# A change to a kernel

A Trainium2 kernel in Tile. Each change is traced through the code before it is run; then its result is given, and at the end why.

## The inputs

From the reference program:

~~~python
D_MODEL = 1024
BATCH = 1
SEQ = 256
DEPTH = 1
GRID_W = 64
CTX_LEN = 256
MIX_WIDTH = D_MODEL // 2
HEAD_DIM = 64
GQA_HEADS = MIX_WIDTH // HEAD_DIM
GQA_KV_HEADS = GQA_HEADS // 4
NA_HEADS = MIX_WIDTH // HEAD_DIM
NA_WIN_ROWS = 8
NA_WIN_COLS = 16
FOURIER_WIDTH = MIX_WIDTH
FOURIER_GROUPS = 4
FOURIER_GROUP_DIM = FOURIER_WIDTH // FOURIER_GROUPS
CONV_WIDTH = MIX_WIDTH
CONV_KERNEL = 31
N_BRANCHES = 4
N_EXPERTS = 16
N_EXPERT_GROUPS = 4
EXPERTS_PER_GROUP = N_EXPERTS // N_EXPERT_GROUPS
TOP_K = 2
EXPERT_FF = D_MODEL // 2
Q_BLOCK = 128
ROPE_THETA = 10000.0
EPS = 1e-6
ATTN_SCALE = HEAD_DIM ** -0.5
GQA_Q_WIDTH = GQA_HEADS * HEAD_DIM
GQA_KV_WIDTH = GQA_KV_HEADS * HEAD_DIM
NA_WIDTH = NA_HEADS * HEAD_DIM
PROJ_SIZES = (GQA_Q_WIDTH, GQA_KV_WIDTH, GQA_KV_WIDTH, NA_WIDTH, NA_WIDTH, NA_WIDTH,
              FOURIER_WIDTH, 2 * CONV_WIDTH, N_BRANCHES * D_MODEL)
PROJ_SPLITS = tuple(int(v) for v in np.cumsum(PROJ_SIZES)[:-1])
def setup_inputs(seed: int = 0) -> dict:
    key = jax.random.key(seed)
    ks = jax.random.split(key, 22)
    D = D_MODEL
    def nrm(k, shape, std):
        return jax.random.normal(k, shape, jnp.float32) * std
    return {
        "x": nrm(ks[0], (BATCH, SEQ, D), 1.0),
        "c": nrm(ks[1], (BATCH, D), 1.0),
        "ctx": nrm(ks[2], (BATCH, CTX_LEN, D), 1.0),
        "c_ctx": nrm(ks[3], (D,), 1.0),
        "w_mod": nrm(ks[4], (DEPTH, D, 6 * D), 0.5 * D ** -0.5),
        "b_mod": nrm(ks[5], (DEPTH, 6 * D), 0.02),
        "norm1_g": 1.0 + nrm(ks[6], (DEPTH, D), 0.02),
        "norm2_g": 1.0 + nrm(ks[7], (DEPTH, D), 0.02),
        "w_in": nrm(ks[8], (DEPTH, D, IN_WIDTH), D ** -0.5),
        "q_norm_g": 1.0 + nrm(ks[9], (DEPTH, HEAD_DIM), 0.02),
        "k_norm_g": 1.0 + nrm(ks[10], (DEPTH, HEAD_DIM), 0.02),
        "na_rpb": nrm(ks[11], (DEPTH, NA_HEADS, 2 * NA_WIN_ROWS - 1, 2 * NA_WIN_COLS - 1), 0.02),
        "conv_w": nrm(ks[12], (DEPTH, CONV_KERNEL, CONV_WIDTH), CONV_KERNEL ** -0.5),
        "conv_b": nrm(ks[13], (DEPTH, CONV_WIDTH), 0.01),
        "conv_norm_g": 1.0 + nrm(ks[14], (DEPTH, CONV_WIDTH), 0.02),
        "w_branch": nrm(ks[15], (DEPTH, N_BRANCHES, MIX_WIDTH, D), MIX_WIDTH ** -0.5),
        "w_out": nrm(ks[16], (DEPTH, D, D), D ** -0.5),
        "w_router": nrm(ks[17], (D, N_EXPERTS), D ** -0.5),
        "router_bias": nrm(ks[18], (N_EXPERTS,), 0.01),
        "w_expert_gu": nrm(ks[19], (DEPTH, N_EXPERTS, D, 2 * EXPERT_FF), D ** -0.5),
        "w_expert_down": nrm(ks[20], (DEPTH, N_EXPERTS, EXPERT_FF, D), EXPERT_FF ** -0.5),
        "final_norm_g": 1.0 + nrm(ks[21], (D,), 0.02),
    }
def setup_inputs(seed=0):
    import zlib
    import numpy as np
    out = dict(_drawn_inputs(seed))
    spreads = {}
    factors = {'norm1_g': 5.516,
     'q_norm_g': 5.938,
     'k_norm_g': 8.0,
     'na_rpb': 64.0,
     'conv_b': 28.343,
     'conv_norm_g': 38.879,
     'final_norm_g': 7.511,
     'norm2_g': 7.797,
     'router_bias': 3.606}
    for name, (base, spread) in spreads.items():
        noise = np.random.default_rng([zlib.crc32(name.encode()), seed]).standard_normal(out[name].shape)
        drawn = base * np.exp(spread * noise) if base else spread * noise
        out[name] = __import__('jax').numpy.asarray(drawn.astype(out[name].dtype))
    for name, factor in factors.items():
        out[name] = (out[name] * factor).astype(out[name].dtype)
    return out
~~~

## The kernel

This version passes the check below. Parts that the changes do not touch are left out, as marked.

~~~python
from contextlib import ExitStack
import numpy as np
import concourse.bass as bass
import concourse.tile as tile
from concourse import mybir
from concourse._compat import with_exitstack
F32 = mybir.dt.float32
F32R = mybir.dt.float32r
I32 = mybir.dt.int32
BF16 = mybir.dt.bfloat16
AF = mybir.ActivationFunctionType
ALU = mybir.AluOpType
AX = mybir.AxisListType
ET = mybir.EngineType
PSUM = bass.MemoryType.PSUM
P = 128
D = 1024
S = 256
NK = D // P
NT = S // P
HD = 64
NH = 8
MIX = 512
IN_W = 7936
NE = 16
FF = 512
CAP = 64
KC = 31
EPS = 1e-6
GRID_W = 64
NEG = -1.0e30
_PK = {}
# ... lines 33 to 40 left out
PKW = _off
@with_exitstack
def mixer_moe(ctx: ExitStack, tc: tile.TileContext, A, out, dbg=None):
    nc = tc.nc
    V, SC, G, PE = nc.vector, nc.scalar, nc.gpsimd, nc.tensor
    def dump(name, ap):
        if dbg is not None and name in dbg:
            nc.gpsimd.dma_start(dbg[name], ap)
    N_W, N_H = 4, 9
    cp = ctx.enter_context(tc.tile_pool(name="cp", bufs=1))
    small = ctx.enter_context(tc.tile_pool(name="small", bufs=4))
    wp = ctx.enter_context(tc.tile_pool(name="wp", bufs=N_W))
    hp = ctx.enter_context(tc.tile_pool(name="hp", bufs=N_H))
    banks = {}
    def set_banks(stack, name, **n):
        banks["pool"] = stack.enter_context(tc.tile_pool(name=name, bufs=1, space=PSUM))
        banks["n"] = n
    def pt(tag, name):
        return banks["pool"].tile([P, 512], F32, tag=tag, bufs=banks["n"][tag], name=name)
    def mm_t(name):
        return pt("mm", name)
    def sc_t(name):
        return pt("sc", name)
    def tr_t(name):
        return pt("tr", name)
    def o_t(name):
        return pt("o", name)
    pk = cp.tile([P, PKW], F32, name="pk")
    nc.scalar.dma_start(pk, A["pk"])
    def pks(n):
        o, w = _PK[n]
        return pk[:, o : o + w]
# ... lines 73 to 75 left out
    xs = cp.tile([P, NT, D], F32, name="xs")
    nc.scalar.dma_start(xs, A["x"].rearrange("(t p) d -> p t d", p=P))
    g1c = cp.tile([P, NK], F32, name="g1c")
    a1 = cp.tile([P, NK, 2], F32, name="a1")
    sh1 = cp.tile([P, NK, 2], F32, name="sh1")
    a2 = cp.tile([P, NK], F32, name="a2")
    sh2 = cp.tile([P, NK], F32, name="sh2")
    crow = cp.tile([P, NE], F32, name="crow")
    G2 = [cp.tile([P, 512], F32, name=f"G2_{i}") for i in range(2)]
    def rstd_of(dst, ssum, n, cols):
        G.tensor_scalar(dst, ssum, 1.0 / n, EPS, op0=ALU.mult, op1=ALU.add)
        G.tensor_tensor(dst, dst, mhalf[:, 0:1].to_broadcast([P, cols]) if cols > 2 else mhalf[:, :cols], op=ALU.pow)
    rp = ctx.enter_context(tc.tile_pool(name="rp", bufs=1))
    ident16 = rp.tile([P, P], BF16, name="ident16")
# ... lines 90 to 92 left out
    hl = phase_a.enter_context(tc.tile_pool(name="hl", bufs=6))
    mp = phase_a.enter_context(tc.tile_pool(name="mp", bufs=1))
    wr2 = mp.tile([P, NK, NE], F32, name="wr2")
    tri16 = mp.tile([P, P], BF16, name="tri16")
    ones16 = mp.tile([P, P], BF16, name="ones16")
    G.tensor_copy(tri16, pks("tri"))
    G.tensor_copy(ones16, ones)
    def big(name, dt=F32):
        return hp.tile([P, 2048], dt, tag="h", name=name)
    def t4(name, shape):
        n = int(np.prod(shape[1:]))
        t = mp.tile([P, 1152], F32, tag="t4", bufs=4, name=name)[:, :n]
        return t if len(shape) == 2 else t.rearrange("p (a b) -> p a b", a=shape[1])
    def t2(name, shape=(P, 512)):
        t = mp.tile([P, 512], F32, tag="t2", bufs=7, name=name)
        if len(shape) == 2:
            return t
        if len(shape) == 3:
            return t.rearrange("p (a b) -> p a b", a=shape[1])
        return t.rearrange("p (a b c) -> p a b c", a=shape[1], b=shape[2])
    cc = pks("cc").rearrange("p (k r) -> p k r", r=2)
    cth = small.tile([P, NK, 2], F32, name="cth", tag="cth", bufs=1)
    SC.activation(cth, cc, AF.Tanh, scale=0.5)
    csil = mp.tile([P, NK, 32], F32, name="csil")
    V.memset(csil, 0.0)
    V.scalar_tensor_tensor(cth, cth, 1.0, cc, op0=ALU.add, op1=ALU.mult)
    V.tensor_scalar_mul(csil[:, :, 0:2], cth, 0.5)
    bm = pks("bm").rearrange("p (s j b) -> p s j b", s=3, j=4)
    def mod_set(s, out):
        acc = pt("md", f"mod{s}")
        for k in range(NK):
            wm = wp.tile([P, 2048], F32, tag="w", name=f"wm{s}_{k}")
            nc.sync.dma_start(wm, A["w_mod"][k * P : (k + 1) * P, 2048 * s : 2048 * (s + 1)])
            for j in range(4):
                PE.matmul(acc[32 * j : 32 * j + 32, :], csil[:, k, :], wm[:, 512 * j : 512 * (j + 1)],
                          start=(k == 0), stop=(k == NK - 1))
            yield
        m = t2(f"m{s}")
        for h in range(2):
            (V.tensor_copy if h else SC.copy)(m[:, 256 * h : 256 * h + 256], acc[:, 256 * h : 256 * h + 256])
        t = tr_t(f"mt_{s}")
        for b in range(4):
            PE.transpose(t[:, 128 * b : 128 * (b + 1)], m[:, 128 * b : 128 * (b + 1)], ident)
        mt = small.tile([P, 4, 4, 2], F32, name=f"mc_{s}", tag="mc", bufs=2)
        V.tensor_tensor(mt.rearrange("p j b r -> p b j r"), t.rearrange("p (b j r) -> p b j r", b=4, j=4)[:, :, :, 0:2],
                        bm[:, s].rearrange("p j b -> p b j").unsqueeze(3).to_broadcast([P, 4, 4, 2]), op=ALU.add)
        out.append(mt)
    def mod_vec(i, dst):
        acc = mp.tile([P, D], F32, name=f"acc{i}", tag="macc", bufs=1)
        for k2 in range(NK // 2):
            wm = wp.tile([P, 2, D], F32, tag="w", name=f"wv{i}_{k2}")
            nc.sync.dma_start(wm, A["w_mod"][2 * P * k2 : 2 * P * (k2 + 1), D * i : D * (i + 1)]
                              .rearrange("(k p) n -> p k n", p=P))
            for k in (2 * k2, 2 * k2 + 1):
                for j in range(2):
                    s = slice(512 * j, 512 * j + 512)
                    if k == 0:
                        V.tensor_scalar_mul(acc[:, s], wm[:, k % 2, s], csil[:, k, 0:1])
                    else:
                        V.scalar_tensor_tensor(acc[:, s], wm[:, k % 2, s], csil[:, k, 0:1], acc[:, s],
                                               op0=ALU.mult, op1=ALU.add)
                yield
        t = pt("md", f"mt_{i}")
        for b in range(NK):
            PE.matmul(t[:, 2 * b : 2 * b + 2], acc[:, P * b : P * (b + 1)], ones[:, 0:2], start=True, stop=True)
        V.tensor_tensor(dst, t[:, : 2 * NK].rearrange("p (b r) -> p b r", r=2)[:, :, 0],
                        pks("bm")[:, NK * i : NK * (i + 1)], op=ALU.add)
    def row_of(t, col, m=P):
        for b in range(4):
            PE.matmul(t[:, P * b : P * (b + 1)], col[:, b : b + 1].to_broadcast([P, m]), ident, start=True, stop=True)
    def turned_norm(src, dst, xT, name):
        ssum = small.tile([P, NT], F32, name=f"ss{name}", tag="ss")
        for t in range(NT):
            SC.activation(xT[:, 1024 * t : 1024 * (t + 1)], src[:, t, :], AF.Square, accum_out=ssum[:, t : t + 1])
        rstd = small.tile([P, NT], F32, name=f"rs{name}", tag="rs")
        rstd_of(rstd, ssum, D, NT)
        for t in range(NT):
            V.tensor_scalar_mul(dst[:, t, :], src[:, t, :], rstd[:, t : t + 1])
        for kk in range(4):
            tp = tr_t(f"xtr{name}{kk}")
            for k2 in range(2):
                for t in range(NT):
                    PE.transpose(tp[:, 256 * k2 + 128 * t : 256 * k2 + 128 * (t + 1)],
                                 dst[:, t, (2 * kk + k2) * P : (2 * kk + k2 + 1) * P], ident)
            (SC.copy if kk % 2 else V.tensor_copy)(xT[:, 512 * kk : 512 * (kk + 1)], tp)
        return xT.rearrange("p (k t) -> p k t", k=NK)
    H = []
    def modulated(xT, r, name):
        hi = big(f"hhi{name}", F32R).rearrange("p (k t) -> p k t", k=NK)
        lo = big(f"hlo{name}", F32R).rearrange("p (k t) -> p k t", k=NK)
        for k in range(NK):
            f = xT[:, k, :]
# ... lines 185 to 202 left out
    def side_work():
        for every, first, steps, g in list(aside):
            if n_prod[0] >= first and n_prod[0] % every == 0:
                for _ in range(steps):
                    if next(g, "end") == "end":
                        aside[:] = [a for a in aside if a[3] is not g]
                        break
    def stream(src, kt, name, sub=V.tensor_tensor):
        raw = wp.tile([P, 2048], F32, tag="w", name=f"w_{name}")
        n = 2048 // kt
        nc.sync.dma_start(raw.rearrange("p (k n) -> p k n", k=kt), src.rearrange("(k p) n -> p k n", p=P))
        ws = []
        for q in range(2):
            s = slice(1024 * q, 1024 * (q + 1))
            w = [hl.tile([P, 1024], F32R, tag="hl", name=f"w{c}_{name}{q}") for c in "hl"]
            SC.copy(w[0], raw[:, s])
            sub(w[1], raw[:, s], w[0].bitcast(F32), op=ALU.subtract)
            ws.append([v.rearrange("p (k n) -> p k n", n=n) for v in w])
        return ws
    def product(src, kt, targets, name, ws=None):
        ws = ws or stream(src, kt, name)
        for dst, f in targets:
            for k in range(kt):
                w = ws[2 * k // kt]
                for wi, xi in ((0, 0), (0, 1), (1, 0)):
                    a, b = f(k, w[wi][:, k % (kt // 2), :], xi)
                    PE.matmul(dst, a, b, start=(k == 0 and wi + xi == 0), stop=(k == kt - 1 and wi == 1))
        n_prod[0] += 1
        side_work()
    def tok_major(X, t):
        return lambda k, w, xi: (X[xi][:, k, 128 * t : 128 * (t + 1)], w)
    def ch_major(X, ct):
        return lambda k, w, xi: (w[:, 128 * ct : 128 * (ct + 1)], X[xi][:, k, :])
    def in_cols(c0, name, kind, rs=(0,), ws=None):
        accs = [mm_t(f"{name}_{r}") for r in rs]
        targets = [(a[:, 256 * i : 256 * (i + 1)], kind(H[r], i)) for a, r in zip(accs, rs) for i in range(2)]
        product(A["w_in"][:, c0 : c0 + 256], NK, targets, name, ws)
        return accs
    def halves(acc):
        return acc.rearrange("p (c q) -> p c q", c=2)
    ws0 = stream(A["w_in"][:, :256], NK, "gq0", G.tensor_tensor)
    modulated(xlT, 0, "l")
# ... lines 245 to 247 left out
    for n in ("q", "k"):
        ccs = mp.tile([P, NT, HD], F32, name=f"rc{n}")
        sss = mp.tile([P, NT, HD], F32, name=f"rs{n}")
        G.tensor_tensor(ccs, ropec, pks(f"{n}g").unsqueeze(1).to_broadcast([P, NT, HD]), op=ALU.mult)
        G.tensor_tensor(sss, ropes, pks(f"{n}gs").unsqueeze(1).to_broadcast([P, NT, HD]), op=ALU.mult)
        rt[n] = (ccs, sss)
    def rest_of_mod():
# ... lines 255 to 258 left out
        V.tensor_tensor(wr2, wr, a2.unsqueeze(2).to_broadcast([P, NK, NE]), op=ALU.mult)
        t = pt("md", "crow")
        for k in range(NK):
            PE.matmul(t[:, :NE], sh2[:, k : k + 1].to_broadcast([P, P]), wr[:, k, :], start=(k == 0), stop=(k == NK - 1))
        V.tensor_copy(crow, t[:, :NE])
        yield
        yield from mod_vec(2, g1c)
        g2c = small.tile([P, NK], F32, name="g2c", tag="g2c", bufs=1)
# ... lines 267 to 273 left out
        yield
    aside.append((1, 2, 1, rest_of_mod()))
    def rope(dst, src, n, t, nh):
        ccs, sss = rt[n]
        b = lambda ap: ap.unsqueeze(1).to_broadcast([P, nh, ap.shape[-1]])
        tmp = mp.tile([P, nh, HD], F32, name=f"ropet_{n}{t}", tag=f"ropet{n}", bufs=1)
        V.tensor_tensor(tmp[:, :, 0::2], src[:, :, 1::2], b(sss[:, t, 0::2]), op=ALU.mult)
        V.tensor_tensor(tmp[:, :, 1::2], src[:, :, 0::2], b(sss[:, t, 1::2]), op=ALU.mult)
        V.tensor_tensor(src, src, b(ccs[:, t, :]), op=ALU.mult)
        V.tensor_tensor(dst, src, tmp, op=ALU.add)
    def head_rstd(dst, src, nh, name):
        sq = t2(f"sq_{name}")[:, : nh * HD].rearrange("p (h d) -> p h d", h=nh)
        SC.activation(sq, src, AF.Square)
        V.tensor_reduce(dst, sq, axis=AX.X, op=ALU.add)
        rstd_of(dst, dst, HD, nh)
    def split(hi, lo, src, scale=None):
        if scale is None:
            SC.copy(hi, src)
            V.tensor_sub(lo, src, hi.bitcast(F32))
        else:
            SC.activation(hi, src, AF.Copy, scale=scale)
            V.scalar_tensor_tensor(lo, src, scale, hi.bitcast(F32), op0=ALU.mult, op1=ALU.subtract)
    qG = big("qG", F32R).rearrange("p (a i q) -> p a i q", a=2, i=4)
    qs = mp.tile([P, NT, NH], F32, name="qs")
    gq = [in_cols(256 * c, f"gq{c}", tok_major, ws=None if c else ws0)[0] for c in range(2)]
    ctxs = big("ctxs").rearrange("p (t d) -> p t d", t=NT)
    nc.sync.dma_start(ctxs, A["ctx"].rearrange("(t p) d -> p t d", p=P))
    modulated(turned_norm(ctxs, ctxs, big("xTc"), "c"), 1, "c")
    for t in range(NT):
        qq = t2(f"qq{t}", (P, NH, HD))
        for c in range(2):
            SC.copy(qq[:, 4 * c : 4 * c + 4, :], gq[c][:, 256 * t : 256 * t + 256].rearrange("p (h d) -> p h d", h=4))
        head_rstd(qs[:, t, :], qq, NH, f"q{t}")
        G.tensor_scalar_mul(qs[:, t, :], qs[:, t, :], HD ** -0.5)
        qr = t2(f"qr{t}", (P, 4, 2, HD))
        for g in range(2):
            rope(qr[:, :, g, :], qq[:, 4 * g : 4 * g + 4, :], "q", t, 4)
        tp = tr_t(f"qtr{t}")
        for i in range(4):
            PE.transpose(tp[:, 128 * i : 128 * (i + 1)], qr[:, i].rearrange("p g d -> p (g d)"), ident)
        s = slice(128 * t, 128 * (t + 1))
        split(qG[:, 0, :, s], qG[:, 1, :, s], tp.rearrange("p (i q) -> p i q", i=4))
    kT = mp.tile([P, 2, 4, P], F32R, name="kT")
    vg = mp.tile([P, 4, P], F32, name="vg")
    gkv = in_cols(512, "gkv", tok_major, (0, 1))
    for r in range(2):
        for t in range(NT):
            kt = 2 * r + t
            acc = gkv[r][:, 256 * t : 256 * t + 256]
            SC.copy(vg[:, kt, :], acc[:, 128:256])
            kk = mp.tile([P, 2, HD], F32, name=f"kk{kt}", tag="kk", bufs=2)
            SC.copy(kk, acc[:, :128].rearrange("p (h d) -> p h d", h=2))
            kr = small.tile([P, 2], F32, name=f"kr{kt}", tag="kr")
            head_rstd(kr, kk, 2, f"k{kt}")
            kn = mp.tile([P, 2, HD], F32, name=f"kn{kt}", tag="kn", bufs=2)
            for h in range(2):
                V.tensor_scalar_mul(kk[:, h, :], kk[:, h, :], kr[:, h : h + 1])
            if r == 0:
                rope(kn, kk, "k", t, 2)
            else:
                V.tensor_tensor(kn, kk, pks("kg").unsqueeze(1).to_broadcast([P, 2, HD]), op=ALU.mult)
            tp = tr_t(f"ktr{kt}")
            PE.transpose(tp[:, :P], kn.rearrange("p h d -> p (h d)"), ident)
            split(kT[:, 0, kt, :], kT[:, 1, kt, :], tp[:, :P])
    CT = 4
    zp = t4("zp", (P, CT, S + KC - 1))
    G.memset(zp[:, :, 0 : KC // 2], 0.0)
    G.memset(zp[:, :, KC // 2 + S :], 0.0)
    tb = t4("tb", (P, CT, S))
    for c in range(2):
        acc, = in_cols(3328 + 256 * c, f"cb{c}", ch_major)
        SC.activation(tb[:, 2 * c : 2 * c + 2, :], halves(acc), AF.Tanh, scale=0.5)
    cv = t4("cv", (P, CT, S))
    convw = pks("convw").rearrange("p (c k) -> p c k", c=CT)
    for c in range(2):
        acc, = in_cols(2816 + 256 * c, f"ca{c}", ch_major)
        V.scalar_tensor_tensor(zp[:, 2 * c : 2 * c + 2, KC // 2 : KC // 2 + S], tb[:, 2 * c : 2 * c + 2, :], 1.0,
                               halves(acc), op0=ALU.add, op1=ALU.mult)
    def conv_taps():
        for ct in range(CT):
            V.tensor_scalar_mul(cv[:, ct, :], zp[:, ct, 0:S], convw[:, ct, 0:1])
            for j in range(1, KC):
                V.scalar_tensor_tensor(cv[:, ct, :], zp[:, ct, j : j + S], convw[:, ct, j : j + 1], cv[:, ct, :],
                                       op0=ALU.mult, op1=ALU.add)
                yield
            V.tensor_scalar(cv[:, ct, :], cv[:, ct, :], 0.5, pks("convb")[:, ct : ct + 1], op0=ALU.mult, op1=ALU.add)
    taps = conv_taps()
    aside.append((1, 0, 4, taps))
    def attention(name, q_of, k_of, v_of, scale_of, bias, y):
        yhi, ylo = y
        for m in range(NH // 2):
            PTs = []
            for hh in range(2):
                h = 2 * m + hh
                prs = [t2(f"p{name}{h}{t}") for t in range(NT)]
                if bias is not None:
                    for t in range(NT):
                        nc.gpsimd.dma_start(prs[t][:, :S], bias[h, P * t : P * (t + 1), :])
                PT = []
                for t in range(NT):
                    s = sc_t(f"s{name}{h}{t}")
                    for i, (a, b) in enumerate(((0, 0), (0, 1), (1, 0))):
                        PE.matmul(s, q_of(h, t, a), k_of(h, b), start=(i == 0), stop=(i == 2))
                    pr = prs[t]
                    if bias is not None:
                        V.tensor_tensor(s[:, :S], s[:, :S], pr[:, :S], op=ALU.add)
                    nm = small.tile([P, 1], F32, name=f"nm{name}{h}{t}", tag="nm")
                    V.tensor_reduce(nm, s, axis=AX.X, op=ALU.max, negate=True)
                    sc = scale_of(h, t)
                    if sc is not None:
                        G.tensor_scalar_mul(nm, nm, sc)
                    sm = small.tile([P, 1], F32, name=f"sm{name}{h}{t}", tag="sm")
                    SC.activation(pr, s, AF.Exp, bias=nm, scale=1.0 if sc is None else sc, accum_out=sm)
                    V.reciprocal(sm, sm)
                    V.tensor_scalar_mul(pr, pr, sm)
                    tp = tr_t(f"pt{name}{h}{t}")
                    for kt in range(4):
                        PE.transpose(tp[:, 128 * kt : 128 * (kt + 1)], pr[:, 128 * kt : 128 * (kt + 1)], ident)
                    pT = t2(f"PT{name}{h}{t}")
                    SC.copy(pT, tp)
                    PT.append(pT)
                PTs.append(PT)
            o = tr_t(f"o{name}{m}")
            for t in range(NT):
                for kt in range(4):
                    for hh in range(2):
                        PE.matmul(o[64 * hh : 64 * hh + 64, 128 * t : 128 * t + 128], v_of(2 * m + hh, kt),
                                  PTs[hh][t][:, 128 * kt : 128 * kt + 128], start=(kt == 0), stop=(kt == 3))
            split(yhi[:, m, :], ylo[:, m, :], o[:, :S])
    def new_y(n):
        y = big(f"y{n}", F32R).rearrange("p (a c t) -> p a c t", a=2, c=4)
        return y[:, 0], y[:, 1]
    kTn = [big(f"kTn{i}", F32R).rearrange("p (m k) -> p m k", m=4) for i in range(2)]
    for c in range(2):
        accs = in_cols(1280 + 256 * c, f"nk{c}", ch_major, (0, 1))
        for r in range(2):
            m, s = slice(2 * c, 2 * c + 2), slice(256 * r, 256 * r + 256)
            split(kTn[0][:, m, s], kTn[1][:, m, s], halves(accs[r]))
    vn = big("vn").rearrange("p (k c) -> p k c", k=4)
    for c in range(2):
        accs = in_cols(1792 + 256 * c, f"nv{c}", tok_major, (0, 1))
        for r in range(2):
            SC.copy(vn[:, 2 * r : 2 * r + 2, 256 * c : 256 * c + 256], halves(accs[r]))
    y0 = new_y(0)
    attention("g",
              lambda h, t, a: qG[64 * (h // 4) : 64 * (h // 4) + 64, a, h % 4, 128 * t : 128 * t + 128],
              lambda h, a: kT[64 * (h // 4) : 64 * (h // 4) + 64, a].rearrange("p k n -> p (k n)"),
              lambda h, kt: vg[:, kt, 64 * (h // 4) : 64 * (h // 4) + 64],
              lambda h, t: qs[:, t, h : h + 1], None, y0)
    dump("y0", y0[0].bitcast(F32))
    qN = big("qN", F32R).rearrange("p (a m q) -> p a m q", a=2, m=4)
    for c in range(2):
        acc, = in_cols(768 + 256 * c, f"nq{c}", ch_major)
        m = slice(2 * c, 2 * c + 2)
        split(qN[:, 0, m, :], qN[:, 1, m, :], halves(acc), HD ** -0.5)
    uf = t4("uf", (P, NT, MIX))
    for c in range(2):
        acc, = in_cols(2304 + 256 * c, f"fu{c}", tok_major)
        SC.copy(uf[:, :, 256 * c : 256 * c + 256], halves(acc))
    y1 = new_y(1)
    attention("n",
              lambda h, t, a: qN[64 * (h % 2) : 64 * (h % 2) + 64, a, h // 2, 128 * t : 128 * t + 128],
              lambda h, a: kTn[a][64 * (h % 2) : 64 * (h % 2) + 64, h // 2, :],
              lambda h, kt: vn[:, kt, 64 * h : 64 * h + 64],
              lambda h, t: None, A["bias"], y1)
    dump("y1", y1[0].bitcast(F32))
    def fourier():
        dft = t4("dft", (P, 1024))
        nc.sync.dma_start(dft, A["dft"][:, :1024])
        dfd = mp.tile([P, 256], F32, name="dfd")
        nc.sync.dma_start(dfd, A["dft"][:, 1024:])
        y = new_y(2)
        for g in range(4):
            acc = mm_t(f"fa{g}")
            for t in range(NT):
                PE.matmul(acc, uf[:, t, 128 * g : 128 * g + 128], dft[:, 512 * t : 512 * t + 512],
                          start=(t == 0), stop=(t == NT - 1))
            fa = t2(f"fa{g}s")
            SC.copy(fa, acc)
            o = tr_t(f"fy{g}")
            PE.matmul(o[:, :S], dfd[:, :128], fa[:, :256], start=True, stop=False)
            PE.matmul(o[:, :S], dfd[:, 128:], fa[:, 256:], start=False, stop=True)
            split(y[0][:, g, :], y[1][:, g, :], o[:, :S])
        dump("y2", y[0].bitcast(F32))
        return y
    def conv_post():
        for _ in taps:
            pass
        y = new_y(3)
        sq = big("csq")
        cvf = cv.rearrange("p c t -> p (c t)")
        SC.activation(sq[:, :1024], cvf, AF.Square)
        ss = tr_t("css")
        for t in range(NT):
            for ct in range(CT):
                PE.matmul(ss[:, 2 * t : 2 * t + 2], sq[:, 256 * ct + 128 * t : 256 * ct + 128 * t + 128],
                          ones[:, 0:2], start=(ct == 0), stop=(ct == CT - 1))
        rs = small.tile([P, NT], F32, name="crs", tag="rs")
        V.tensor_copy(rs, ss[:, 0:4].rearrange("p (t r) -> p t r", r=2)[:, :, 0])
        rstd_of(rs, rs, MIX, NT)
        bc = tr_t("cbc")
        for t in range(NT):
            PE.matmul(bc[:, 128 * t : 128 * t + 128], rs[:, t : t + 1].to_broadcast([P, P]), ident,
                      start=True, stop=True)
        hg = small.tile([P, CT], F32, name="chg", tag="chg", bufs=1)
        G.tensor_scalar_mul(hg, pks("convg"), 0.5)
        V.tensor_tensor(cv, cv, bc[:, :S].unsqueeze(1).to_broadcast([P, CT, S]), op=ALU.mult)
        th = sq[:, 1024:].rearrange("p (c t) -> p c t", c=CT)
        for ct in range(CT):
            SC.activation(th[:, ct, :], cv[:, ct, :], AF.Tanh, scale=hg[:, ct : ct + 1])
            V.scalar_tensor_tensor(cv[:, ct, :], th[:, ct, :], 1.0, cv[:, ct, :], op0=ALU.add, op1=ALU.mult)
            split(y[0][:, ct, :], y[1][:, ct, :], cv[:, ct, :], hg[:, ct : ct + 1])
        dump("y3", y[0].bitcast(F32))
        return y
    units = [(hp, "h")] * (N_H - 2) + [(wp, "w")] * N_W
    n_units = [0]
    W = {}
    def load_units(n):
        for _ in range(n):
            e, q = divmod(n_units[0], 6)
            pool, tag = units[n_units[0] % len(units)]
            n_units[0] += 1
            t = pool.tile([P, 2, 1024], F32, name=f"we{e}_{q}", tag=tag)
            src = A["w_gu"][e, 256 * q : 256 * (q + 1), :] if q < 4 else A["w_down"][e, 256 * (q - 4) : 256 * (q - 3), :]
            nc.sync.dma_start(t, src.rearrange("(k p) n -> p k n", p=P))
            W.setdefault(e, ([], []))[q // 4].extend([t[:, 0, :], t[:, 1, :]])
    merged = big("merged").rearrange("p (k t) -> p k t", k=NK)
    gp = phase_a.enter_context(tc.tile_pool(name="gp", bufs=3))
    for n, get in ((0, lambda: y0), (1, lambda: y1), (2, fourier), (3, conv_post)):
# ... lines 503 to 505 left out
        for half in range(2):
            gts = []
            for c in range(2):
                acc, = in_cols(3840 + 1024 * n + 512 * half + 256 * c, f"gl{n}{half}{c}", ch_major)
                gt = gp.tile([P, 512], F32, name=f"gt{n}{half}{c}", tag="gt")
                SC.activation(gt, acc, AF.Tanh, scale=0.5)
                gts.append(gt)
            zs = [mm_t(f"z{n}{half}{c}") for c in range(2)]
            product(A["w_branch"][n][:, 512 * half : 512 * half + 512], 4,
                    [(zs[dt // 2][:, 256 * (dt % 2) : 256 * (dt % 2) + 256], ch_major(y, dt)) for dt in range(4)],
                    f"br{n}{half}")
            for c in range(2):
                k0 = 4 * half + 2 * c
                mt = merged[:, k0 : k0 + 2, :].rearrange("p k t -> p (k t)")
                if n == 0:
                    V.scalar_tensor_tensor(mt, gts[c], 1.0, zs[c], op0=ALU.add, op1=ALU.mult)
                else:
                    V.scalar_tensor_tensor(gts[c], gts[c], 1.0, zs[c], op0=ALU.add, op1=ALU.mult)
                    G.tensor_tensor(mt, mt, gts[c], op=ALU.add)
# ... lines 525 to 527 left out
    aside.clear()
    mh = big("mh", F32R).rearrange("p (k t) -> p k t", k=NK)
    ml = big("ml", F32R).rearrange("p (k t) -> p k t", k=NK)
    for k in range(NK):
        split(mh[:, k, :], ml[:, k, :], merged[:, k, :], 0.5)
# ... lines 533 to 539 left out
    ssp = small.tile([P, NT, 4], F32, name="ssp", tag="ssp", bufs=1)
    for c in range(4):
        accs = [mm_t(f"wo{c}{t}") for t in range(NT)]
# ... lines 543 to 560 left out
    NG = 4
    N8 = NT * NG
    rstd = rp.tile([P, NT], F32, name="rstd2")
    V.tensor_reduce(rstd, ssp, axis=AX.X, op=ALU.add)
    rstd_of(rstd, rstd, D, NT)
    scr = rp.tile([P, NT, NE], F32, name="scr")
# ... lines 567 to 569 left out
    V.tensor_scalar(scr, scr, 1.0, None, op0=ALU.add)
# ... lines 571 to 573 left out
    sel = rp.tile([P, N8, 4], F32, name="sel")
# ... lines 575 to 577 left out
    def rank4(v, n, name):
        vi = v.unsqueeze(3).to_broadcast([P, n, 4, 4])
        vj = v.unsqueeze(2).to_broadcast([P, n, 4, 4])
        gt = rp.tile([P, n, 4, 4], F32, name=f"gt_{name}")
        eq = rp.tile([P, n, 4, 4], F32, name=f"eq_{name}")
        V.tensor_tensor(gt, vj, vi, op=ALU.is_gt)
        V.tensor_tensor(eq, vj, vi, op=ALU.is_equal)
        gf, ef = (v.rearrange("p n i j -> p (n i j)") for v in (gt, eq))
        V.tensor_tensor(ef, ef, low4[:, : 16 * n], op=ALU.mult)
        V.tensor_tensor(gf, gf, ef, op=ALU.add)
        rk = rp.tile([P, n, 4], F32, name=f"rk_{name}")
        V.tensor_reduce(rk, gt, axis=AX.X, op=ALU.add)
        return rk
    rk = rank4(sel, N8, "e")
    gsc = rp.tile([P, N8, 4], F32, name="gsc")
    V.scalar_tensor_tensor(gsc, rk, 1.5, sel, op0=ALU.is_lt, op1=ALU.mult)
    gsum = rp.tile([P, N8], F32, name="gsum")
    V.tensor_reduce(gsum, gsc, axis=AX.X, op=ALU.add)
    grk = rank4(gsum.rearrange("p (t g) -> p t g", t=NT), NT, "g")
    gsel = rp.tile([P, N8], F32, name="gsel")
    V.tensor_scalar(gsel, grk.rearrange("p t g -> p (t g)"), 0.5, None, op0=ALU.is_lt)
    mask = rp.tile([P, N8, 4], BF16, name="mask")
# ... lines 600 to 609 left out
    key = rp.tile([P, NT, NE], F32, name="key")
    V.tensor_tensor(key, cum[:, : NT * NE].rearrange("p (t e) -> p t e", t=NT), maskv, op=ALU.mult)
    key16 = rp.tile([P, NT, NE], BF16, name="key16")
    G.tensor_copy(key16, key)
    cnt = rp.tile([P, NE], I32, name="cnt")
# ... lines 615 to 622 left out
    gate = rp.tile([P, NT, NE], F32, name="gate")
    V.tensor_tensor(gate, maskv, scr, op=ALU.mult)
    gs = rp.tile([P, NT], F32, name="gs")
    V.tensor_reduce(gs, gate, axis=AX.X, op=ALU.add)
    V.reciprocal(gs, gs)
    V.tensor_tensor(gate, gate, gs.unsqueeze(2).to_broadcast([P, NT, NE]), op=ALU.mult)
# ... lines 629 to 635 left out
    def pinned(ins):
        return ins if free_order else tc.keep_in_program_order(ins)
    def mm(*a, **k):
        pinned(PE.matmul(*a, **k))
    def tr(*a):
        pinned(PE.transpose(*a))
    N_W2 = 5
    w2 = ctx.enter_context(tc.tile_pool(name="w2", bufs=N_W2))
    units += [(w2, "w2")] * N_W2
    ep = ctx.enter_context(tc.tile_pool(name="ep", bufs=2))
    def vt(tag, ov):
        return tag + "v" if ov else tag
    def onehot(e0, ne, blk, name, tag, bufs):
        res = []
        for t in range(NT):
            oh = ep.tile([P, ne, CAP], F32R, name=f"oh{name}{t}", tag=f"{tag}{t}", bufs=bufs)
            io = iota.unsqueeze(1).to_broadcast([P, ne, CAP])
            kb = key[:, t, e0 : e0 + ne].unsqueeze(2).to_broadcast([P, ne, CAP])
            if blk == 0:
                V.tensor_tensor(oh, io, kb, op=ALU.is_equal)
            else:
                V.scalar_tensor_tensor(oh[:, 0, :], iota, float(CAP * blk), kb[:, 0, :], op0=ALU.add, op1=ALU.is_equal)
            res.append(oh)
        return res
    def gather_step(hg, oh, k, name):
        if k % 4 == 0:
            hg.append(ep.tile([P, 4, 4 * CAP], F32, name=f"hg{name}{k}", tag="hg", bufs=3))
# ... lines 663 to 674 left out
    def gather_one(oh, name):
        rows = ep.tile([P, 2, 512], F32, name=f"rw{name}", tag="rwv", bufs=1)
# ... lines 677 to 685 left out
        hg = ep.tile([P, 2 * NK, CAP], F32, name=f"hg{name}", tag="y2v", bufs=1)
        tp = o_t(f"gt{name}")
# ... lines 688 to 695 left out
    def slot_gate(oh, i, e, name, ov=False):
        tp = (o_t if ov else tr_t)(f"gs{name}")
        for p in range(2):
            for t in range(NT):
                mm(tp[64 * p : 64 * p + 64, 0:2], oh[t][:, i, :].bitcast(F32),
                          gate[:, t, e : e + 1].to_broadcast([P, 2]), start=(t == 0), stop=(t == NT - 1))
        gsl = ep.tile([P, 1], F32, name=f"gsl{name}", tag=vt("gsl", ov), bufs=1 if ov else 4)
        V.tensor_copy(gsl, tp[:, 0:1])
        return gsl
    def turned(e0, e1, blk, name, ov=False):
        tp = (o_t if ov else tr_t)(f"ot{name}")
        for t in range(NT):
            for p, e in enumerate((e0, e1)):
                mm(tp[64 * p : 64 * p + 64, 128 * t : 128 * t + 128], key16[:, t, e : e + 1].to_broadcast([P, CAP]),
                          ident16, start=True, stop=True)
        ohT = ep.tile([P, S], F32R, name=f"oT{name}", tag=vt("oT", ov), bufs=1 if ov else 2)
        V.tensor_scalar(ohT, tp[:, :S], pks("slot")[:, blk : blk + 1], None, op0=ALU.is_equal)
        return ohT
    def up(hg_of, gu, name, ov=False, beside=lambda k: None):
        acc = (o_t if ov else mm_t)(f"gu{name}")
        for k in range(NK):
            wv = gu[k].rearrange("p (a j n) -> p a j n", a=2, j=2)
            for j in range(2):
                mm(acc[64 * j : 64 * j + 64, :].rearrange("p (a n) -> p a n", a=2), hg_of(k), wv[:, :, j, :],
                   start=(k == 0), stop=(k == NK - 1))
            beside(k)
        si = ep.tile([P, 256], F32, name=f"si{name}", tag=vt("si", ov), bufs=1)
        SC.activation(si, acc[:, :256], AF.Silu)
        V.tensor_tensor(si, si, acc[:, 256:], op=ALU.mult)
        return si
    def turned_hidden(hid, name, ov=False):
        tp = (o_t if ov else tr_t)(f"ht{name}")
        for c in range(2):
            tr(tp[:, 128 * c : 128 * c + 128], hid[:, 128 * c : 128 * c + 128], ident)
        hT = ep.tile([P, 2, 2, CAP], F32, name=f"hT{name}", tag=vt("hT", ov), bufs=1)
        V.tensor_copy(hT.rearrange("p c j s -> p (c j s)"), tp[:, :256])
        return hT
    def down_raw(hT, dn, flip, name, ov=False):
        y = (o_t if ov else mm_t)(f"y{name}")
        for f in range(4):
            for p in range(2):
                j = p ^ flip
                mm(y[64 * p : 64 * p + 64, :], hT[:, f % 2, f // 2, :], dn[f][:, 512 * j : 512 * j + 512],
                   start=(f == 0), stop=(f == 3))
        return y
    def down(hT, dn, gsl, flip, name):
        y = down_raw(hT, dn, flip, name)
        ys = ep.tile([P, 512], F32, name=f"ys{name}", tag="ys", bufs=1)
        V.scalar_tensor_tensor(ys, y, gsl, G2[flip], op0=ALU.mult, op1=ALU.mult)
        return ys
    def add_to_x(t, j, mms, name):
        o = sc_t(f"sc{name}{t}{j}")
        for i, (a, b) in enumerate(mms):
            mm(o, a, b, start=(i == 0), stop=(i == len(mms) - 1))
        ao = xs[:, t, 512 * j : 512 * j + 512]
        V.tensor_tensor(ao, ao, o, op=ALU.add)
    engs = [ET.PE, ET.DVE, ET.Activation]
    def overflow(e, blk, oh):
# ... lines 754 to 762 left out
        ys = ep.tile([P, 2, 512], F32, name=f"ys{n}", tag="rwv", bufs=1)[:, 0, :]
        y2 = ep.tile([P, 2, 512], F32R, name=f"y2{n}", tag="y2v", bufs=1)
# ... lines 765 to 781 left out
    def finish(i):
        flip = i % 2
        ys = down(hTs.pop(i), W[i][1], gates_.pop(i), flip, f"e{i}")
        if flip == 0:
            pairs[i // 2] = [ep.tile([P, 2, 512], F32R, name=f"y{n}{i}", tag=f"y{n}", bufs=1) for n in "hl"]
        yh, yl = pairs[i // 2]
        for p in range(2):
            r = slice(64 * p, 64 * p + 64)
            split(yh[r, p ^ flip, :], yl[r, p ^ flip, :], ys[r, :])
    def scatter(pair, t, j):
        add_to_x(t, j, [(ohTs[pair][j][:, 128 * t : 128 * t + 128], v[:, j, :]) for v in pairs[pair]], f"e{pair}")
    def turn_hidden(i):
        hTs[i] = turned_hidden(hids.pop(i), f"e{i}")
    def turn_pair(pair, j):
        ohTs.setdefault(pair, []).append(turned(2 * pair + j, 2 * pair + 1 - j, 0, f"e{pair}_{j}"))
    def new_group(e0):
        ohs[e0 // 4] = onehot(e0, 4, 0, f"g{e0}", "oh", 2)
        hgs[e0 // 4] = []
    def gate_of(i):
        gates_[i] = slot_gate(ohs[i // 4], i % 4, i, f"e{i}")
# ... lines 802 to 804 left out
    for i in range(NE):
# ... lines 806 to 810 left out
        if i % 4 == 3 and i + 1 < NE:
            new_group(i + 1)
            for k in range(NK):
                beside[k].append(lambda k=k: gather_step(hgs[g], ohs[g], k, f"g{i + 1}"))
        beside[1].append(lambda: gate_of(i))
        if i >= 1:
            beside[3].append(lambda: turn_hidden(i - 1))
        if i >= 3 and i % 2 == 1:
            for n in range(4):
                beside[(2, 4, 5, 7)[n]].append(lambda n=n: scatter((i - 3) // 2, n // 2, n % 2))
        if i >= 2 and i % 2 == 0:
            for j in range(2):
                beside[2 * j + 4].append(lambda j=j: turn_pair(i // 2 - 1, j))
        q, hg = i % 4, hgs[i // 4]
        hids[i] = up(lambda k: hg[k // 4][:, k % 4, CAP * q : CAP * q + CAP], W[i][0], f"e{i}",
                     beside=lambda k: [f() for f in beside[k]])
        if i >= 1:
            finish(i - 1)
# ... lines 829 to 841 left out
    last = wp.tile([P, 2048], F32, tag="w", name="last")
    fng = last[:, :D]
    nc.scalar.dma_start(fng, A["fng"].unsqueeze(0).to_broadcast([P, D]))
    fs = small.tile([P, NT], F32, name="fs", tag="ss")
    fr = small.tile([P, NT], F32, name="fr", tag="rs")
    fss = small.tile([P, NT, 2], F32, name="fss", tag="fss", bufs=1)
    for t in range(NT):
        SC.activation(last[:, D : D + 512], xs[:, t, :512], AF.Square, accum_out=fss[:, t, 0:1])
        V.scalar_tensor_tensor(last[:, D + 512 :], xs[:, t, 512:], 1.0, xs[:, t, 512:], op0=ALU.mult, op1=ALU.mult,
                               accum_out=fss[:, t, 1:2])
        V.tensor_tensor(fs[:, t : t + 1], fss[:, t, 0:1], fss[:, t, 1:2], op=ALU.add)
    rstd_of(fr, fs, D, NT)
    for t in range(NT):
        for h in range(2):
            s = slice(512 * h, 512 * h + 512)
            V.scalar_tensor_tensor(xs[:, t, s], xs[:, t, s], fr[:, t : t + 1], fng[:, s], op0=ALU.mult, op1=ALU.mult)
            (nc.sync if h else nc.scalar).dma_start(out[128 * t : 128 * t + 128, s], xs[:, t, s])
def _rope_tables():
    t = np.arange(S)
    row = (t // GRID_W).astype(np.float32)
    col = (t % GRID_W).astype(np.float32)
    n = HD // 4
    inv = (np.float32(10000.0) ** (-np.arange(n, dtype=np.float32) / np.float32(n))).astype(np.float32)
    ang = np.concatenate([row[:, None] * inv, col[:, None] * inv], axis=-1).astype(np.float32)
    c, s = np.cos(ang), np.sin(ang)
    cc = np.repeat(c, 2, axis=1)
    ss = np.stack([-s, s], axis=-1).reshape(S, HD)
    return cc.astype(np.float32), ss.astype(np.float32)
def _dft_tables():
    l = np.arange(S)
    a = 2.0 * np.pi * ((l[:, None] * l[None, :]) % S) / S
    d = np.arange(P)
    b = 2.0 * np.pi * ((d[:, None] * d[None, :]) % P) / P
    cl = np.concatenate([np.cos(a), np.sin(a)], axis=1) / np.sqrt(S)
    cl = cl.reshape(NT, P, 2 * S).transpose(1, 0, 2).reshape(P, -1)
    cd = np.concatenate([np.cos(b), -np.sin(b)], axis=1) / np.sqrt(P)
    return np.concatenate([cl, cd], axis=1).astype(np.float32)
def _cols(v):
    return np.asarray(v).reshape(-1, P).T
def layout(i):
    f = {k: np.asarray(v) for k, v in i.items()}
    rows = lambda v: np.broadcast_to(np.asarray(v)[None, :], (P, v.shape[0]))
    swap = lambda v: v.reshape(-1, 2)[:, ::-1].reshape(-1)
    cc, ss = _rope_tables()
    tab = lambda v: v.reshape(NT, P, HD).transpose(1, 0, 2).reshape(P, -1)
    qg, kg = f["q_norm_g"][0], f["k_norm_g"][0]
    parts = dict(
        cc=np.stack([_cols(f["c"][0]), _cols(f["c_ctx"])], axis=2).reshape(P, -1),
        n1g=_cols(f["norm1_g"][0]), n2g=_cols(f["norm2_g"][0]),
        ident=np.eye(P), convw=f["conv_w"][0].T.reshape(4, P, KC).transpose(1, 0, 2).reshape(P, -1),
        convb=_cols(f["conv_b"][0]), convg=_cols(f["conv_norm_g"][0]),
        ones=np.ones((P, P)), tri=np.triu(np.ones((P, P))),
        iota=rows(np.arange(1, CAP + 1)), ropec=tab(cc), ropes=tab(ss),
        qg=rows(qg), qgs=rows(swap(qg)), kg=rows(kg), kgs=rows(swap(kg)),
        wr=f["w_router"].reshape(NK, P, NE).transpose(1, 0, 2).reshape(P, -1), rb=rows(f["router_bias"]),
        low4=rows(np.tile(np.tril(np.ones((4, 4)), -1).reshape(-1), 8)), mhalf=np.full((P, 2), -0.5),
        bm=_cols(f["b_mod"][0]),
        slot=np.arange(P)[:, None] % CAP + 1 + CAP * np.arange(4)[None, :],
# ... lines 900 to 912 left out
    return dict(
        pk=pk, x=f["x"][0], ctx=f["ctx"][0], w_mod=f["w_mod"][0], w_in=f["w_in"][0],
        dft=_dft_tables(), bias=bias, w_branch=f["w_branch"][0], w_out=f["w_out"][0],
        w_gu=f["w_expert_gu"][0], w_down=f["w_expert_down"][0], fng=f["final_norm_g"],
    )
def kernel(**inputs):
    import concourse.bacc as bacc
    from concourse.bass_utils import run_bass_kernel_spmd
    nc = bacc.Bacc("TRN2", target_bir_lowering=False, num_devices=1)
    arrays, aps = {}, {}
    for n, a in layout(inputs).items():
        a = np.ascontiguousarray(a)
        arrays[f"in_{n}_dram"] = a
        aps[n] = nc.dram_tensor(f"in_{n}_dram", a.shape, mybir.dt.from_np(a.dtype), kind="ExternalInput").ap()
    out = nc.dram_tensor("out_0_dram", (S, D), F32, kind="ExternalOutput").ap()
    with tile.TileContext(nc) as tc:
        mixer_moe(tc, aps, out)
    r = run_bass_kernel_spmd(nc, [arrays], core_ids=[0])
    return np.asarray(r.results[0]["out_0_dram"]).reshape(1, S, D)
~~~

## The check

Each version is built for the chip and then run in the instruction-level simulator with its race detector on. The run must end, and the outputs must be finite and agree with the reference within bounds. A version can fail by a data race, a semaphore race, a deadlock, NaN or inf, wrong values, a read of memory that it has not written, or a refusal by the build. The simulator fills memory that was never written with NaN and refuses most reads of bytes that still belong to an earlier tile. Tile gives a tile its slot at its first write; tiles of one tag take their slots in the order in which the code first writes them, while other ready work may be reordered; a deadlock over slots is found when the kernel is built.

## Change 1, to the kernel above

~~~diff
--- before.py
+++ after.py
@@ -18,6 +18,7 @@
 S = 256
 NK = D // P
 NT = S // P
+HS = S // 2 + 1
 HD = 64
 NH = 8
 MIX = 512
@@ -99,12 +100,12 @@
     G.tensor_copy(ones16, ones)
     def big(name, dt=F32):
         return hp.tile([P, 2048], dt, tag="h", name=name)
-    def t4(name, shape):
+    def t4(name, shape, dt=F32):
         n = int(np.prod(shape[1:]))
-        t = mp.tile([P, 1152], F32, tag="t4", bufs=4, name=name)[:, :n]
+        t = mp.tile([P, 1152], dt, tag="t4", bufs=4, name=name)[:, :n]
         return t if len(shape) == 2 else t.rearrange("p (a b) -> p a b", a=shape[1])
-    def t2(name, shape=(P, 512)):
-        t = mp.tile([P, 512], F32, tag="t2", bufs=7, name=name)
+    def t2(name, shape=(P, 512), dt=F32, tag="t2", bufs=7):
+        t = mp.tile([P, 512], dt, tag=tag, bufs=bufs, name=name)
         if len(shape) == 2:
             return t
         if len(shape) == 3:
@@ -293,7 +294,12 @@
         else:
             SC.activation(hi, src, AF.Copy, scale=scale)
             V.scalar_tensor_tensor(lo, src, scale, hi.bitcast(F32), op0=ALU.mult, op1=ALU.subtract)
-    qG = big("qG", F32R).rearrange("p (a i q) -> p a i q", a=2, i=4)
+    def stacked(dst, lower, upper, eng):
+        for h in range(2):
+            own, other = slice(64 * h, 64 * h + 64), slice(64 - 64 * h, 128 - 64 * h)
+            eng[0](dst(h)[own], lower[own])
+            eng[1](dst(h)[other], upper[own])
+    qG = big("qG", F32R).rearrange("p (g i q) -> p g i q", g=2, i=4)
     qs = mp.tile([P, NT, NH], F32, name="qs")
     gq = [in_cols(256 * c, f"gq{c}", tok_major, ws=None if c else ws0)[0] for c in range(2)]
     ctxs = big("ctxs").rearrange("p (t d) -> p t d", t=NT)
@@ -311,9 +317,12 @@
         tp = tr_t(f"qtr{t}")
         for i in range(4):
             PE.transpose(tp[:, 128 * i : 128 * (i + 1)], qr[:, i].rearrange("p g d -> p (g d)"), ident)
-        s = slice(128 * t, 128 * (t + 1))
-        split(qG[:, 0, :, s], qG[:, 1, :, s], tp.rearrange("p (i q) -> p i q", i=4))
-    kT = mp.tile([P, 2, 4, P], F32R, name="kT")
+        qhl = [t2(f"q{v}{t}", (P, 4, P), F32R, "st", 1) for v in "hl"]
+        split(*qhl, tp.rearrange("p (i q) -> p i q", i=4))
+        stacked(lambda g: qG[:, g, :, 128 * t : 128 * (t + 1)], *qhl, (G.tensor_copy, SC.copy))
+    kG = big("kG", F32R)
+    kT = kG[:, :1024].rearrange("p (g k n) -> p g k n", g=2, k=4)
+    kTl = kG[:, 1024:1536].rearrange("p (k n) -> p k n", k=4)
     vg = mp.tile([P, 4, P], F32, name="vg")
     gkv = in_cols(512, "gkv", tok_major, (0, 1))
     for r in range(2):
@@ -334,7 +343,9 @@
                 V.tensor_tensor(kn, kk, pks("kg").unsqueeze(1).to_broadcast([P, 2, HD]), op=ALU.mult)
             tp = tr_t(f"ktr{kt}")
             PE.transpose(tp[:, :P], kn.rearrange("p h d -> p (h d)"), ident)
-            split(kT[:, 0, kt, :], kT[:, 1, kt, :], tp[:, :P])
+            kh = mp.tile([P, P], F32R, name=f"kh{kt}", tag="kh", bufs=2)
+            split(kh, kTl[:, kt, :], tp[:, :P])
+            stacked(lambda g: kT[:, g, kt, :], kh, kh, (G.tensor_copy, SC.copy))
     CT = 4
     zp = t4("zp", (P, CT, S + KC - 1))
     G.memset(zp[:, :, 0 : KC // 2], 0.0)
@@ -372,8 +383,8 @@
                 PT = []
                 for t in range(NT):
                     s = sc_t(f"s{name}{h}{t}")
-                    for i, (a, b) in enumerate(((0, 0), (0, 1), (1, 0))):
-                        PE.matmul(s, q_of(h, t, a), k_of(h, b), start=(i == 0), stop=(i == 2))
+                    for i in range(2):
+                        PE.matmul(s, q_of(h, t, i), k_of(h, i), start=(i == 0), stop=(i == 1))
                     pr = prs[t]
                     if bias is not None:
                         V.tensor_tensor(s[:, :S], s[:, :S], pr[:, :S], op=ALU.add)
@@ -408,52 +419,64 @@
         accs = in_cols(1280 + 256 * c, f"nk{c}", ch_major, (0, 1))
         for r in range(2):
             m, s = slice(2 * c, 2 * c + 2), slice(256 * r, 256 * r + 256)
-            split(kTn[0][:, m, s], kTn[1][:, m, s], halves(accs[r]))
+            khl = [t2(f"nk{v}{c}{r}", (P, 2, S), F32R, "st", 1) for v in "hl"]
+            split(*khl, halves(accs[r]))
+            stacked(lambda h: kTn[h][:, m, s], *khl, (G.tensor_copy, SC.copy))
     vn = big("vn").rearrange("p (k c) -> p k c", k=4)
     for c in range(2):
         accs = in_cols(1792 + 256 * c, f"nv{c}", tok_major, (0, 1))
         for r in range(2):
             SC.copy(vn[:, 2 * r : 2 * r + 2, 256 * c : 256 * c + 256], halves(accs[r]))
+    def half(h, i):
+        return slice(64 * h, 64 * h + 64) if i else slice(0, P)
     y0 = new_y(0)
     attention("g",
-              lambda h, t, a: qG[64 * (h // 4) : 64 * (h // 4) + 64, a, h % 4, 128 * t : 128 * t + 128],
-              lambda h, a: kT[64 * (h // 4) : 64 * (h // 4) + 64, a].rearrange("p k n -> p (k n)"),
+              lambda h, t, i: qG[half(h // 4, i), h // 4, h % 4, 128 * t : 128 * t + 128],
+              lambda h, i: (kTl[half(h // 4, 1)] if i else kT[:, h // 4]).rearrange("p k n -> p (k n)"),
               lambda h, kt: vg[:, kt, 64 * (h // 4) : 64 * (h // 4) + 64],
               lambda h, t: qs[:, t, h : h + 1], None, y0)
     dump("y0", y0[0].bitcast(F32))
-    qN = big("qN", F32R).rearrange("p (a m q) -> p a m q", a=2, m=4)
+    qN = big("qN", F32R).rearrange("p (h m q) -> p h m q", h=2, m=4)
+    qNl = t4("qNl", (P, 4, S), F32R)
     for c in range(2):
         acc, = in_cols(768 + 256 * c, f"nq{c}", ch_major)
         m = slice(2 * c, 2 * c + 2)
-        split(qN[:, 0, m, :], qN[:, 1, m, :], halves(acc), HD ** -0.5)
+        qh = t2(f"nqh{c}", (P, 2, S), F32R, "st", 1)
+        split(qh, qNl[:, m, :], halves(acc), HD ** -0.5)
+        stacked(lambda h: qN[:, h, m, :], qh, qh, (G.tensor_copy, SC.copy))
     uf = t4("uf", (P, NT, MIX))
     for c in range(2):
         acc, = in_cols(2304 + 256 * c, f"fu{c}", tok_major)
         SC.copy(uf[:, :, 256 * c : 256 * c + 256], halves(acc))
     y1 = new_y(1)
     attention("n",
-              lambda h, t, a: qN[64 * (h % 2) : 64 * (h % 2) + 64, a, h // 2, 128 * t : 128 * t + 128],
-              lambda h, a: kTn[a][64 * (h % 2) : 64 * (h % 2) + 64, h // 2, :],
+              lambda h, t, i: (qNl[half(h % 2, 1)] if i else qN[:, h % 2])[:, h // 2, 128 * t : 128 * t + 128],
+              lambda h, i: kTn[h % 2][half(h % 2, i), h // 2, :],
               lambda h, kt: vn[:, kt, 64 * h : 64 * h + 64],
               lambda h, t: None, A["bias"], y1)
     dump("y1", y1[0].bitcast(F32))
     def fourier():
-        dft = t4("dft", (P, 1024))
-        nc.sync.dma_start(dft, A["dft"][:, :1024])
+        dft = t4("dft", (P, 4 * HS))
+        nc.sync.dma_start(dft, A["dft"][:, : 4 * HS])
         dfd = mp.tile([P, 256], F32, name="dfd")
-        nc.sync.dma_start(dfd, A["dft"][:, 1024:])
+        nc.sync.dma_start(dfd, A["dft"][:, 4 * HS :])
         y = new_y(2)
         for g in range(4):
             acc = mm_t(f"fa{g}")
             for t in range(NT):
-                PE.matmul(acc, uf[:, t, 128 * g : 128 * g + 128], dft[:, 512 * t : 512 * t + 512],
+                PE.matmul(acc[:, : 2 * HS], uf[:, t, 128 * g : 128 * g + 128], dft[:, 2 * HS * t : 2 * HS * (t + 1)],
                           start=(t == 0), stop=(t == NT - 1))
             fa = t2(f"fa{g}s")
-            SC.copy(fa, acc)
+            SC.copy(fa[:, : 2 * HS], acc[:, : 2 * HS])
             o = tr_t(f"fy{g}")
-            PE.matmul(o[:, :S], dfd[:, :128], fa[:, :256], start=True, stop=False)
-            PE.matmul(o[:, :S], dfd[:, 128:], fa[:, 256:], start=False, stop=True)
-            split(y[0][:, g, :], y[1][:, g, :], o[:, :S])
+            for i in range(2):
+                PE.matmul(o[:, 256 * i : 256 * i + HS], dfd[:, 128 * i : 128 * i + 128], fa[:, HS * i : HS * (i + 1)],
+                          start=True, stop=True)
+            sn = t2(f"fs{g}")
+            SC.copy(sn[:, :HS], o[:, 256 : 256 + HS])
+            V.tensor_tensor(sn[:, 256 : 256 + HS], o[:, :HS], sn[:, :HS], op=ALU.add)
+            V.tensor_tensor(sn[:, 256 + HS : 512], o[:, HS - 2 : 0 : -1], sn[:, HS - 2 : 0 : -1], op=ALU.subtract)
+            split(y[0][:, g, :], y[1][:, g, :], sn[:, 256:])
         dump("y2", y[0].bitcast(F32))
         return y
     def conv_post():
@@ -872,8 +895,10 @@
     a = 2.0 * np.pi * ((l[:, None] * l[None, :]) % S) / S
     d = np.arange(P)
     b = 2.0 * np.pi * ((d[:, None] * d[None, :]) % P) / P
-    cl = np.concatenate([np.cos(a), np.sin(a)], axis=1) / np.sqrt(S)
-    cl = cl.reshape(NT, P, 2 * S).transpose(1, 0, 2).reshape(P, -1)
+    sn = np.sin(a)[:, :HS]
+    sn[:, HS - 1] = 0.0
+    cl = np.concatenate([np.cos(a)[:, :HS], sn], axis=1) / np.sqrt(S)
+    cl = cl.reshape(NT, P, 2 * HS).transpose(1, 0, 2).reshape(P, -1)
     cd = np.concatenate([np.cos(b), -np.sin(b)], axis=1) / np.sqrt(P)
     return np.concatenate([cl, cd], axis=1).astype(np.float32)
 def _cols(v):
~~~

### Trace

1. The hunks, in order.
 - `HS = S // 2 + 1` is 129.
 - `t4` gains `dt`. `t2` gains `dt`, `tag` and `bufs`, defaulting to the old values.
 - `stacked` is new: for each h, two copies per destination, one between the same partitions and one to the opposite 64.
 - `qG` is indexed by group. Tiles `qh{t}`, `ql{t}` use tag `"st"`, bufs 1.
 - `kT` moves from `mp` into `kG`, an `"h"` tile, with `kTl` beside it. `kh` is new, tag `"kh"`, bufs 2.
 - Attention scores go from three matmuls to two.
 - `kTn` is filled through `nkh`/`nkl`, tag `"st"`, bufs 1.
 - `qN` is indexed by head parity. `qNl` takes a `"t4"` slot and `qh` (nq) takes `"st"`.
 - `fourier` computes 129 columns and mirrors them. `_dft_tables` packs 4·129 columns.

2. Is the score algebra intact? For group g, `qG[own, g]` is q_hi and `qG[other, g]` is q_lo. `kT[:, g]` holds k_hi in both halves. The 128-row matmul gives q_hi·k_hi + q_lo·k_hi. The second takes `qG[half(g, 1), g]` (q_hi) against `kTl[half(g, 1)]` (k_lo). The three old products are all there. For the neighbourhood branch, `qN` has q_hi twice and `kTn[h]` has k_hi over k_lo, and the second matmul is q_lo·k_hi from `qNl` and `kTn[own]`. The same three products result.

3. Are the partition slices right? h=0: own is 0:64, other is 64:128. h=1: own is 64:128, other is `slice(0, 64)`. Shapes agree, e.g. `qG[:, g, :, 128*t:...]` is [64, 4, 128] against [64, 4, 128] of `qhl`. The sources are SBUF tiles, so `G.tensor_copy` meets no PSUM operand. The other copy is on ScalarE, with input and output starting at different partitions; each operand has its own start.

4. How do the new `"st"` tiles get their slots? The line is `qhl = [t2(f"q{v}{t}", (P, 4, P), F32R, "st", 1) for v in "hl"]`. It calls `mp.tile([P, 512], dt, tag=tag, bufs=bufs, name=name)` twice, with names `qh0` and `ql0`, both tag `"st"`, both bufs 1. The names differ but the tag is shared, and a shared tag shares its slots. The tag therefore has one slot of 2048 bytes per partition.

5. The first trip, t=0, by hand. `split(*qhl, tp...)` has `scale` None, so two instructions follow.
 - `SC.copy(hi, src)` is the first write of `qh0`. It takes the only `"st"` slot.
 - `V.tensor_sub(lo, src, hi.bitcast(F32))` is the first write of `ql0`, so it needs an `"st"` slot. It also reads `qh0`.
 - The slot returns only when `qh0` is released, after all its accessors. Besides that first write, those are this `tensor_sub` and the two `G.tensor_copy` calls of `stacked` on `lower[own]`.
 So `tensor_sub` waits for a release that depends on `tensor_sub` itself.

6. Could anything break that cycle? Could scheduling order do so? Reordering cannot help, because the dependence is an instruction on its own completion. Could `ql0` be written first? Its only writer is the `tensor_sub`, which reads `qh0`. Could the lambda or rearrange hide the tag? `t2` with a 3-shape returns `t.rearrange(...)`, a view of the same tile. Nothing in the printed lines gives `"st"` a second slot, since every call passes 1. The cycle stands, on every schedule.

7. The other `"st"` uses. `khl = [t2(f"nk{v}{c}{r}", ..., "st", 1) for v in "hl"]` repeats the pattern for all four (c, r) trips. `qh = t2(f"nqh{c}", ...)` in the nq loop is a single tile whose partner `qNl` sits in `"t4"`, so that one would be sound alone. Likewise `kh`, tag `"kh"`, has two slots, with its lo in `kTl`.

8. Do the `"h"` slots hold with `kG` added? Up to the nv products the live tiles are the hi/lo pairs for both rows (4), `qG`, `kG`, `kTn0`, `kTn1` and `vn`: 9 of `N_H = 9`. `y0` is first written in the first attention `split`, after the context pair's last reader `nv1`, so two slots return. `qN` is then the ninth of 2+`qG`+`kG`+2+`vn`+`y0`+1, and fits.

9. `"t4"` has four slots: `zp`, `tb`, `cv`, `qNl`. `uf` takes `tb`'s, freed after the `ca` loop. `dft` takes the next one freed, `qNl`'s after the neighbourhood scores or `zp`'s after the taps; neither waits on `dft`.

10. Fourier indices. The first matmul writes 258 columns; `o` gets 129 at 0 and 129 at 256, ending at 385 of 512. The mirrored slice `127 : 0 : -1` has 127 elements, filling `385:512`. Columns 0..128 take c+s, the rest k=129..255 take c(256−k) − s(256−k), which suits cosine even and sine odd. The zeroed sine at column 128 is sin(πl) = 0 anyway. VectorE's add takes one PSUM and one SBUF input. The Trainium skill, on DVE modes, treats step ±1 as an ordinary pattern, so the reversed read is no evident refusal.

11. Space: `kT` gives back 4096 bytes; `"st"` adds 2048 and `"kh"` 1024. Usage falls, so no refusal for room.

12. Weighing: algebra, mirroring and the other tags close. The `"st"` tag, with one slot for two tiles that one instruction must hold together, is certain and is met when the slots are scheduled, before any simulated value exists. The forecast is a deadlock over slots found by the build.

Verdict before the run: it deadlocks (chance of passing: 3 in 100).

### Result

The version deadlocked.

~~~text
DeadlockException: Deadlock detected!
Tile ql0_445 (needed by I-447, InstTensorTensor from kernel.py::293) is waiting for a slot of tag 'st' of pool 'mp' (bufs=1); all of that tag's slots are held by qh0_444.
Tile ktr0_614 (needed by I-615, InstMatmult from kernel.py::345) is waiting for a slot of tag 'tr' of pool 'psA' (bufs=2); all of that tag's slots are held by qtr0_439, qtr1_472.
Tile kn2_658 (needed by I-661, InstTensorTensor from kernel.py::343) is waiting for a slot of tag 'kn' of pool 'mp' (bufs=2); all of that tag's slots are held by kn0_606, kn1_632.
Tile wh_nv01_1224 (needed by I-1226, InstTensorCopy from kernel.py::219) is waiting for a slot of tag 'hl' of pool 'hl' (bufs=6); all of that tag's slots are held by wh_nk10_1089, wh_nk11_1093, wh_nv00_1220, wl_nk10_1090, wl_nk11_1094, wl_nv00_1221.
Tile nk1_1_1086 (needed by I-1145, InstMatmult from kernel.py::230) is waiting for a slot of tag 'mm' of pool 'psA' (bufs=3); all of that tag's slots are held by nk0_0_952, nk0_1_953, nk1_0_1085.
Tile w_fu0_1977 (needed by I-1978, InstDMACopy from kernel.py::214) is waiting for a slot of tag 'w' of pool 'wp' (bufs=4); all of that tag's slots are held by w_nq0_1830, w_nq1_1904, w_nv0_1218, w_nv1_1348.
If the tiles on a line above must be live at the same time, raise bufs= for their tag or give some of them another tag.
  line 953, in kernel: with tile.TileContext(nc) as tc:
~~~

## Trying a fix

Step 5 found this: I-447 is the `tensor_sub` at line 293, waiting to write `ql0_445` while it reads `qh0_444`, holder of tag "st" (bufs=1). The `nk` pairs repeat the slip. Every "st" call needs bufs 2; moving `kh` into "st" offsets room.

~~~diff
--- before.py
+++ after.py
@@ -318,5 +318,5 @@
         for i in range(4):
             PE.transpose(tp[:, 128 * i : 128 * (i + 1)], qr[:, i].rearrange("p g d -> p (g d)"), ident)
-        qhl = [t2(f"q{v}{t}", (P, 4, P), F32R, "st", 1) for v in "hl"]
+        qhl = [t2(f"q{v}{t}", (P, 4, P), F32R, "st", 2) for v in "hl"]
         split(*qhl, tp.rearrange("p (i q) -> p i q", i=4))
         stacked(lambda g: qG[:, g, :, 128 * t : 128 * (t + 1)], *qhl, (G.tensor_copy, SC.copy))
@@ -344,5 +344,5 @@
             tp = tr_t(f"ktr{kt}")
             PE.transpose(tp[:, :P], kn.rearrange("p h d -> p (h d)"), ident)
-            kh = mp.tile([P, P], F32R, name=f"kh{kt}", tag="kh", bufs=2)
+            kh = t2(f"kh{kt}", (P, 512), F32R, "st", 2)[:, :P]
             split(kh, kTl[:, kt, :], tp[:, :P])
             stacked(lambda g: kT[:, g, kt, :], kh, kh, (G.tensor_copy, SC.copy))
@@ -420,5 +420,5 @@
         for r in range(2):
             m, s = slice(2 * c, 2 * c + 2), slice(256 * r, 256 * r + 256)
-            khl = [t2(f"nk{v}{c}{r}", (P, 2, S), F32R, "st", 1) for v in "hl"]
+            khl = [t2(f"nk{v}{c}{r}", (P, 2, S), F32R, "st", 2) for v in "hl"]
             split(*khl, halves(accs[r]))
             stacked(lambda h: kTn[h][:, m, s], *khl, (G.tensor_copy, SC.copy))
@@ -442,5 +442,5 @@
         acc, = in_cols(768 + 256 * c, f"nq{c}", ch_major)
         m = slice(2 * c, 2 * c + 2)
-        qh = t2(f"nqh{c}", (P, 2, S), F32R, "st", 1)
+        qh = t2(f"nqh{c}", (P, 2, S), F32R, "st", 2)
         split(qh, qNl[:, m, :], halves(acc), HD ** -0.5)
         stacked(lambda h: qN[:, h, m, :], qh, qh, (G.tensor_copy, SC.copy))
~~~

Both halves of each pair get a slot, and earlier users of "st" wait on nothing later. Two slots of 2048 bytes equal the 4096 that `kT` gave back, and the separate 1024 for `kh` disappears, so the pool needs no more than before the change. Hidden until now: the reversed slices in `fourier`, the tight count of nine "h" tiles, and the moved "t4" slots. These look sound, so a pass is likely. Chance of passing: 80 in 100.

The patched version passed the check.

The pass confirms that two slots for "st" close the deadlock and that nothing behind it fails the check; the patched version was not run on a chip. The patch cures the fault and keeps the whole change. `kh` gives up its own tag, so its tiles wait on the pairs' slots; that move was not tested alone, so its need is unproven. Separate tags for the hi and lo tiles, one slot each, would also break the cycle.

## Why change 1 failed

The deciding rule is that tiles of one tag share its `bufs` slots, and that a slot returns only after all accessors of the tile in it. It is a rule of Tile, and the message confirms it. Before the change the splits of the queries and keys wrote both halves into one tile (`qG`, `kT`, `qN`) or, for the neighbourhood keys, into `kTn[0]` and `kTn[1]`, two tiles of the tag "h", which has nine slots. So the subtraction never needed a slot that its own input held.

On a chip. The build stops while the instructions are being ordered, so no program exists and nothing reaches a chip.

The trace in hindsight. The forecast was right, by the right cause. Steps 4 and 5 decided it, and step 6 ruled out reordering as a way out.

The count of nine "h" tiles in step 8 takes the hi and lo tiles of `modulated` as live through `H`, whose filling is partly left out. The pass of the patched version bears out that the slots suffice, and it agrees with steps 2 and 10 on the score algebra and the mirrored Fourier columns, which the patch leaves as they were.

To carry over. When a helper writes one tile and then reads it while first writing a second, check that a tag they share has a slot for every tile of it that must be live at that moment; different names do not separate them.
